# A change to a kernel

A Trainium2 kernel in raw Bass. Each change is traced through the code before it is run; then its result is given, and at the end why.

## The inputs

From the reference program:

~~~python
D_MODEL = 1024
BATCH = 1
SEQ = 1024
DEPTH = 1
DEC_BATCH = 8
DEC_SEQ = 1
PAST_LEN = 512
PAGE_SIZE = 128
HEAD_DIM = 64
DIL_GROUPS = ((128, 1), (512, 4), (2048, 16))
HEADS_PER_GROUP = 4
N_ATTN_HEADS = HEADS_PER_GROUP * len(DIL_GROUPS)
ATTN_W = N_ATTN_HEADS * HEAD_DIM
ATTN_OUT_W = HEADS_PER_GROUP * HEAD_DIM
STRIDE_STEPS = 128
CHUNK = 128
SG_GROUPS = 4
SG_GROUP_W = 128
SG_W = SG_GROUPS * SG_GROUP_W
D_FF = -(-8 * D_MODEL // (3 * 256)) * 256
IN_W = 3 * ATTN_W + 2 * SG_W + 2 * D_MODEL
EPS = 1e-6
SCALE = HEAD_DIM ** -0.5
NEG = -1e30
kernel_name = 'gated_dilated_attn_gmlp_decoder_step'
_drawn_inputs = setup_inputs
def setup_inputs(seed: int = 0) -> dict:
    key = jax.random.key(seed)
    ks = jax.random.split(key, 24)
    f32 = jnp.float32
    def nrm(k, shape, scale):
        return jax.random.normal(k, shape, f32) * scale
    def gain(k, shape):
        return 1.0 + 0.05 * jax.random.normal(k, shape, f32)
    cache_len = [min(w, PAST_LEN) for (w, _) in DIL_GROUPS]
    return {
        'x_prompt': nrm(ks[0], (BATCH, SEQ, D_MODEL), 1.0),
        'x_sample': nrm(ks[1], (DEC_BATCH, DEC_SEQ, D_MODEL), 1.0),
        'cache_win0': nrm(ks[2], (DEPTH, DEC_BATCH, cache_len[0], 2, HEADS_PER_GROUP, HEAD_DIM), 1.0),
        'cache_win1': nrm(ks[3], (DEPTH, DEC_BATCH, cache_len[1], 2, HEADS_PER_GROUP, HEAD_DIM), 1.0),
        'cache_win2': nrm(ks[4], (DEPTH, DEC_BATCH, cache_len[2], 2, HEADS_PER_GROUP, HEAD_DIM), 1.0),
        'g_mix_pre': gain(ks[5], (DEPTH, D_MODEL)),
        'g_mix_post': gain(ks[6], (DEPTH, D_MODEL)),
        'g_ffn_pre': gain(ks[7], (DEPTH, D_MODEL)),
        'g_ffn_post': gain(ks[8], (DEPTH, D_MODEL)),
        'w_in': nrm(ks[9], (DEPTH, D_MODEL, IN_W), D_MODEL ** -0.5),
        'ln_v_g': gain(ks[10], (DEPTH, SG_W)),
        'ln_v_b': nrm(ks[11], (DEPTH, SG_W), 0.02),
        'w_sg': nrm(ks[12], (DEPTH, SG_GROUPS, CHUNK, CHUNK), 0.5 * CHUNK ** -0.5),
        'b_sg': 1.0 + nrm(ks[13], (DEPTH, SG_GROUPS, CHUNK), 0.1),
        'w_proj_attn': nrm(ks[14], (DEPTH, ATTN_OUT_W, D_MODEL), ATTN_OUT_W ** -0.5),
        'w_proj_sg': nrm(ks[15], (DEPTH, SG_W, D_MODEL), SG_W ** -0.5),
        'w_out': nrm(ks[16], (DEPTH, D_MODEL, D_MODEL), D_MODEL ** -0.5),
        'w_gate': nrm(ks[17], (DEPTH, D_MODEL, D_FF), D_MODEL ** -0.5),
        'w_up': nrm(ks[18], (DEPTH, D_MODEL, D_FF), D_MODEL ** -0.5),
        'w_down': nrm(ks[19], (DEPTH, D_FF, D_MODEL), D_FF ** -0.5),
    }
def setup_inputs(seed=0):
    import zlib
    import numpy as np
    out = dict(_drawn_inputs(seed))
    spreads = {}
    factors = {'ln_v_b': 2.759}
    for name, (base, spread) in spreads.items():
        noise = np.random.default_rng([zlib.crc32(name.encode()), seed]).standard_normal(out[name].shape)
        drawn = base * np.exp(spread * noise) if base else spread * noise
        out[name] = __import__('jax').numpy.asarray(drawn.astype(out[name].dtype))
    for name, factor in factors.items():
        out[name] = (out[name] * factor).astype(out[name].dtype)
    return out
~~~

## The kernel

This version passes the check below. Parts that the changes do not touch are left out, as marked.

~~~python
from contextlib import ExitStack
import concourse.bass as bass
from concourse import mybir
ALU = mybir.AluOpType
ACT = mybir.ActivationFunctionType
F32 = mybir.dt.float32
F32R = mybir.dt.float32r
BF16 = mybir.dt.bfloat16
I32 = mybir.dt.int32
P = 128
D = 1024
KD = D // P
SEQ = 1024
NS = 8
NT = SEQ + NS
TG = NT // 3
HD = 64
SLOTS = 4
GROUPS = 3
AW = 768
SGW = 512
FF = 2816
KF = FF // P
U_COL, V_COL = 3 * AW, 3 * AW + SGW
GA_COL = 3 * AW + 2 * SGW
GB_COL = GA_COL + D
DIL = (1, 4, 16)
CKEYS = (128, 128, 32)
EPS = 1e-6
SCALE = HD ** -0.5
NEG = -1e30
STAGES = [("uv", 8, 8), ("qkv0", 9, 9), ("pb", 4, 8), ("gb0", 4, 4), ("qkv1", 9, 9), ("gb1", 4, 4),
          ("ga", 8, 8), ("pa", 2, 8), ("wo", 24, 0), ("ffn", 62, 80), ("tail", 6, 12)]
U0, M0 = {}, {}
_u = _m = 0
for _name, _nu, _nm in STAGES:
    U0[_name], M0[_name] = _u, _m
    _u += _nu
    _m += _nm
UNITS = _u
FG = 4
ROUNDS = KF // FG
RG = (0, 3 * P, 6 * P)
NG = (3 * P, 3 * P, NT - 6 * P)
UF = U0["ffn"] + 2
HEAD = [(0, 0, UF - 2), (0, 1, UF - 2), (1, 0, UF), (1, 1, UF), (1, 2, UF), (0, 2, UF + 2)]
# ... lines 47 to 52 stand in the diff
def rows_of(t):
    return P if t < 8 else NS
def gate_chunks(n):
    return range(0, KD) if n == 0 else range(5 * n + 3, 5 * n + 8)
def gates_done(n):
    return [c // KD for c in gate_chunks(n) if c % KD == KD - 1]
class Steps:
    def __init__(self, eng, sem):
        self.eng, self.sem, self.n, self.term = eng, sem, 0, 0
    def mark(self, ins):
        ins.then_inc(self.sem, 1)
        self.n += 1
    def link(self, ins):
        ins.then_inc(self.sem, 1)
        self.n += 1
        self.eng.wait_ge(self.sem, self.term + self.n)
    def enter(self, i, per):
        self.start, self.per, self.term = self.n, per, i * per
    def leave(self, rounds):
        assert self.n - self.start == self.per, (self.n - self.start, self.per)
        self.n, self.term = self.start + self.per * rounds, 0
def build(nc, A, O):
    ctx = ExitStack()
    sem = lambda name: ctx.enter_context(nc.semaphore(name))
    base = (nc.sbuf_base + 31) // 32 * 32
    RB = KD * NT * 4
    R = [base + RB * i for i in range(5)]
    W = base + 5 * RB
    R4 = base + 4 * RB
# ... lines 82 to 90 left out
    with ctx:
# ... lines 92 to 111 left out
        y2, _ = at("y2", [P, KD, NT], F32, R[3])
# ... lines 113 to 156 left out
        stat, _o = at("stat", [P, 64], F32, _o)
# ... lines 158 to 170 left out
        grow, _o = at("grow", [P, D], F32, _o)
        tA, _o = at("tA", [P, D], F32, _o)
        tB, _o = at("tB", [P, D], F32, _o)
# ... lines 174 to 180 left out
        tb = [(tA, tB, t1b), (t4a, t4b, t1a), (tA, tB, t1b)]
        tz = [at(f"tz{i}", [P, D], F32, R[1] + 4096 * i)[0] for i in range(3)]
        bank = [nc.alloc_psum_tensor(f"bank{i}", [P, 512], F32) for i in range(3)]
        psA = nc.alloc_psum_tensor("psA", [P, 512], F32)
        psB = nc.alloc_psum_tensor("psB", [P, 512], F32)
        psC = nc.alloc_psum_tensor("psC", [P, 512], F32)
        psT = [nc.alloc_psum_tensor(f"psT{i}", [P, 512], F32) for i in range(2)]
# ... lines 188 to 191 left out
        psZ = [psT, psR]
        psZ = [psZ[t % 2] for t in range(7)] + [bank[0:2], [bank[2], psC]]
# ... lines 194 to 225 left out
        xr_in, row_in = [sem(f"x_again{i}") for i in range(9)], sem("gain_row_landed")
# ... lines 227 to 232 left out
        z_turn, z_sq, z_v, z_sd, z_e, z_out = [sem("z_" + s) for s in ("turned", "squared", "var", "sd", "scaled", "stored")]
        z_s = [sem("z_done_dve"), sem("z_done_pool")]
# ... lines 235 to 237 left out
        tok = [slice(P * t, P * t + rows_of(t)) for t in range(9)]
# ... lines 239 to 241 left out
        def x_rows(t):
            return xn[:, t, :] if t < 8 else xs[0:NS, :]
# ... lines 244 to 247 left out
        def _(sp):
# ... lines 249 to 332 left out
            sp.wait_ge(s_oa, 2)
            sp.wait_ge(s_out, 48)
            sp.dma_start(xs[0:NS, :], x_s).then_inc(xr_in[8], 16)
            sp.dma_start(grow[:], A["g_mix_post"][0:1, :].broadcast_to([P, D])).then_inc(row_in, 16)
            for g in range(3):
                for h in range(2):
                    for q in range(4):
                        u = U0["wo"] + 8 * g + 4 * h + q
                        load_w(u, u % 2, chunks(A["w_out"][0], 256 * q, 2, 512 * h, 512), 2)
            wg, wu, wd = A["w_gate"][0], A["w_up"][0], A["w_down"][0]
            def load_pair(u, i, j):
                load_w(u, 0, chunks(wg, 0, 8, 512 * i + P * j, P), 8)
                load_w(u + 1, 1, chunks(wu, 0, 8, 512 * i + P * j, P), 8)
            def load_down(i):
                for j in range(4):
                    load_w(UF + 12 * i + 8 + j, j % 2,
                           wd[bass.ds(512 * i, 512), 256 * j:256 * j + 256].rearrange("(k p) c -> p k c", p=P), 4)
            for j, u in ((0, UF - 2), (1, UF), (0, UF + 2), (2, UF + 4), (3, UF + 6)):
                load_pair(u, 0, j)
            sp.wait_ge(x1_s, 9)
            sp.dma_start(grow[:], A["g_ffn_post"][0:1, :].broadcast_to([P, D])).then_inc(row_in, 16)
            load_down(0)
            with sp.Fori(1, ROUNDS) as i:
                for j in range(FG):
                    load_pair(UF + 12 * i + 2 * j, i, j)
                load_down(i)
            u = U0["tail"]
            for j in range(2):
                load_pair(u + 2 * j, ROUNDS, j)
# ... lines 362 to 372 stand in the diff
            sp.wait_ge(s_out, 48)
            sp.wait_ge(sgv_out, 16)
        @block.tensor
        def _(pe):
            mm = nc.tensor.matmul
            def turn(out, in_):
                k = in_.shape[0]
                return nc.tensor.transpose(out, in_, ident[0:k, 0:k])
            def product3(out, par, ws, hi, lo, k, tg, first, last):
                mm(out[:, 0:TG], w_hi[par][:, ws], hi[:, k, tgc[tg]], start=first, stop=False)
                mm(out[:, 0:TG], w_hi[par][:, ws], lo[:, k, tgc[tg]], start=False, stop=False)
                return mm(out[:, 0:TG], w_lo[par][:, ws], hi[:, k, tgc[tg]], start=False, stop=last)
            def job(m, par, b, tg, kc, width, hi, lo, out=None, wait=True, aside=None):
                if wait:
                    pe.wait_ge(free[tg], m + 1)
                for k in range(kc):
                    if aside and k in aside:
                        aside[k]()
                    ws = slice(width * k + P * b, width * k + P * b + P)
                    ins = product3(out or bank[tg], par, ws, hi, lo, k, tg, k == 0, k == kc - 1)
                return ins.then_inc(full[tg], 1)
            def unit(u, m, par, kc, hi, lo, before=None, after=None, aside=None):
                pe.wait_ge(w_lo_s, u + 1)
                mb_ = 8 // kc
                for b in range(mb_):
                    for tg in range(3):
                        if before and b == 0:
                            before(tg)
                        job(m + b, par, b, tg, kc, P * mb_, hi, lo, aside=aside(tg) if aside else None)
# ... lines 402 to 412 left out
            for step in (0, 1, 2, 3, "a", 4, "b", 5, 6, "c", 7, 8, "d", "e", "f"):
                if isinstance(step, str):
                    first_job("abcdef".index(step))
# ... lines 416 to 490 left out
            def attention(pair, U, M):
# ... lines 492 to 526 left out
                def pv(T, e):
# ... lines 528 to 536 left out
                    for kind, values in enumerate((near, far)):
                        for a, v in enumerate(values):
                            ins = mm(psS[e][0][:, 256 + HD * kind:256 + HD * kind + HD], prT[:, e, b, :], v,
# ... lines 540 to 600 left out
            def merge_step(pair, j, tg):
                if (j, tg) == (0, 1):
                    merge_near(pair)
                elif (j, tg) == (1, 0):
                    merge_place(pair)
                elif (j, tg) == (2, 1):
# ... lines 607 to 614 left out
            def sample_step(j, tg):
# ... lines 616 to 625 left out
                elif j == 5 and tg == 0:
# ... lines 627 to 634 left out
                elif j == 5 and tg == 1:
# ... lines 636 to 643 left out
                elif j == 6 and tg == 0:
# ... lines 645 to 684 left out
            def f_turn(g, k):
# ... lines 686 to 689 left out
                for i in range(3):
                    rows = rows_of(3 * g + i)
                    ins = turn(psT[k % 2][:, P * i:P * i + rows], tb[g][i][0:rows, P * k:P * k + P])
                ins.then_inc(f_t, 1)
            def wo_tile(g, h, q, i, par):
                t = 3 * g + i
                out = psY[h][i][0:rows_of(t), :]
# ... lines 697 to 702 left out
            for g in range(3):
                for n in range(8):
# ... lines 705 to 709 left out
                    for i in range(3):
                        if q == 0 and g:
                            pe.wait_ge(y_free[h], 3 * g - 2 + i)
                        elif q == 0 and h == 0:
# ... lines 714 to 717 left out
                        elif i == 2:
                            ins.then_inc(wo_unit, 1)
                        if g and (n, i) in F_TURNS:
                            f_turn(g - 1, F_TURNS.index((n, i)))
# ... lines 722 to 747 left out
                    pe.wait_ge(y_free[0], 7 + s)
                else:
                    wait_head(s - 3)
                f_job(bank[s % 3], u % 2, tg, ASIDE.get(s, {}))
            def gate_up(i, js):
                for j in js:
                    for e in range(2):
                        pe.wait_ge(w_lo_s, UF + 12 * i + 2 * j + e + 1)
                        for tg in range(3):
                            if isinstance(i, int) and i == 0 and (j, e) == (2, 0):
                                wait_head(9 + tg)
                            pe.wait_ge(free[tg], M0["ffn"] + 16 * i + 2 * j + e + 1)
                            f_job(bank[tg], e, tg)
            def down(i):
                for j in range(4):
                    pe.wait_ge(w_lo_s, UF + 12 * i + 8 + j + 1)
                    for b in range(2):
                        for tg in range(3):
                            if j == 0 and b == 0:
                                pe.wait_ge(ff_l, 12 * i + 9 + tg + 1)
                            pe.wait_ge(free[tg], M0["ffn"] + 16 * i + 8 + 2 * j + b + 1)
                            d_job(bank[tg], w_hi[j % 2], w_lo[j % 2], tg, 4,
                                  lambda k, b=b: slice(256 * k + P * b, 256 * k + P * b + P))
            gate_up(0, (2, 3))
            down(0)
            with pe.Fori(1, ROUNDS) as i:
                gate_up(i, range(FG))
                down(i)
            gate_up(ROUNDS, (0,))
# ... lines 777 to 783 stand in the diff
                ins.then_inc(z_turn, 1)
            for n, (kind, tg, b) in enumerate(TAIL):
                m = M0["tail"] + TAIL_AT[kind] + b
                if (kind, tg, b) == ("d", 1, 0):
                    z_turn_tile(0)
# ... lines 789 to 799 stand in the diff
                    k0, tg0, b0 = TAIL[n - 3]
                    pe.wait_ge(free[tg0], M0["tail"] + TAIL_AT[k0] + b0 + 2)
                if kind == "d":
                    pe.wait_ge(w_lo_s, U0["tail"] + 5 + b // 4)
                    if b == 0:
                        pe.wait_ge(ff_l, 12 * ROUNDS + 3 + tg + 1)
                    d_job(bank[n % 3], d_hi[b // 4], d_lo[b // 4], tg, 2,
                          lambda k, b=b: slice(512 * k + P * (b % 4), 512 * k + P * (b % 4) + P))
                else:
# ... lines 809 to 815 stand in the diff
        @block.scalar
        def _(act):
            fn = nc.scalar.activation
            act.dma_start(g_pre[:], A["g_mix_pre"][0:1, :].broadcast_to([P, D])).then_inc(gpre_in, 16)
            def split(u, par, m_used):
                act.wait_ge(w_in_s[par], 16 * (u // 2 + 1) if isinstance(u, int) else u)
                if m_used is not None:
                    act.wait_ge(full[2], m_used)
                fn(w_hi[par][:], w_raw[par][:], ACT.Copy).then_inc(w_hi_s, 1)
            def split_in(u0, per, i, j, m_used):
                u = u0 + j + 2
                par = u % 2
                if isinstance(i, int):
                    u += per * i
                    if u < UNITS:
                        split(u, par, m_used)
                    return
                act.wait_ge(w_in_s[par], 16 * (u // 2 + 1) + 8 * per * i)
                act.wait_ge(full[2], m_used)
                fn(w_hi[par][:], w_raw[par][:], ACT.Copy).then_inc(w_hi_s, 1)
            def square(t):
                src, rows = (xin[t], P) if t < 8 else (xins, NS)
                act.wait_ge(x_in[t], 16)
                if t >= 6:
                    act.wait_ge(x_sq, t - 5)
                fn(uv[0:rows, 2 + t % 6, 0:D], src[0:rows, :], ACT.Square, accum_out=stat[0:rows, t:t + 1]).then_inc(x_sq, 1)
            def x_high(t):
                n = P if t < 8 else NS
                act.wait_ge(x_t, t + 1)
                for a in range(2):
                    fn(h_hi[:, 4 * a:4 * a + 4, P * t:P * t + n], by4(psX[t % 2][a][:, :], n), ACT.Copy).then_inc(x_hi, 1)
# ... lines 847 to 850 left out
            def rms(t):
                rows = P if t < 8 else NS
                act.wait_ge(x_v, t + 1)
                fn(stat[0:rows, 18 + t:19 + t], stat[0:rows, 9 + t:10 + t], ACT.Sqrt).then_inc(x_sd, 1)
# ... lines 855 to 884 left out
            def qkv_copy(pair, j, tg):
# ... lines 886 to 891 left out
                elif j < 6:
# ... lines 893 to 901 left out
            def kv_copy(pair):
                for a in range(0, 10, 2):
                    act.wait_ge(kv_t, 10 * pair + a + 1)
                    out = vtok[:, 4 * a:4 * a + 4] if a < 6 else kst[:, 4 * (a - 6):4 * (a - 6) + 4]
                    fn(out, by4(psK[a % 4][:, :]), ACT.Copy).then_inc(kv_c[0], 1)
# ... lines 907 to 916 left out
            for j in range(9):
# ... lines 918 to 921 left out
                fn(stat[0:rows, 40:41], stat[0:rows, 39:40], ACT.Sqrt).then_inc(ln_sd, 1)
# ... lines 923 to 939 left out
            def attention(pair, U, M):
                def probs(T, e):
# ... lines 942 to 944 left out
                    for kind, cols in enumerate((slice(256 - n0, 256), slice(256, 256 + 2 * w))):
                        ins = fn(pr[:, e, cols], pr[:, e, cols], ACT.Exp, scale=SCALE, bias=st_at[:, kind, T, e:e + 1],
                                 accum_out=st_at[:, kind, T, 2 + e:3 + e])
                    ins.then_inc(at_p, 1)
                def copy0(T, e):
# ... lines 950 to 954 left out
                    fn(prT[:, e, 0:half, :], by4(psT[0][:, :])[:, 0:half], ACT.Copy).then_inc(at_c0, 1)
# ... lines 956 to 985 left out
            def merge_back(pair):
                for hh in range(2):
                    act.wait_ge(mg_o, 2 * pair + hh + 1)
                    fn(oaT[:, pair, 512 * hh:512 * hh + 512].rearrange("p (i r) -> p r i", r=4), by4(psR[hh][:, :]), ACT.Copy
                       ).then_inc(mg_done, 1)
            def merge_in(pair, j, tg):
                if (j, tg) == (0, 1):
                    merge_copy(pair)
                elif (j, tg) == (1, 1):
                    merge_exp(pair)
                elif (j, tg) == (2, 1):
# ... lines 997 to 1022 left out
            for j in range(8):
                for tg in range(3):
                    act.wait_ge(full[tg], M0["ga"] + j + 1)
                    fn(ga[:, j, tgc[tg]], bank[tg][:, 0:TG], ACT.Tanh, scale=0.5).then_inc(free[tg], 1)
                    if j == 5 and tg == 1:
                        act.wait_ge(s_ssr, 1)
                        fn(ssr[:, 0:312], ssr[:, 0:312], ACT.Exp, scale=SCALE, bias=stat[0:32, 53:54],
                           accum_out=stat[0:32, 54:55]).then_inc(s_exp, 1)
# ... lines 1031 to 1053 left out
            def y_first(g, i):
                t, rows, T = 3 * g + i, rows_of(3 * g + i), tb[g][i]
# ... lines 1056 to 1058 left out
                fn(T[0:rows, 512:D], bank[i][0:rows, :], ACT.Square, accum_out=stat[0:rows, i:i + 1])
                fn(T[0:rows, 0:512], bank[i][0:rows, :], ACT.Copy).then_inc(y_free[0], 1)
            def y_second(g):
                for i in range(3):
                    t, rows, T = 3 * g + i, rows_of(3 * g + i), tb[g][i]
                    act.wait_ge(y_full[1], t + 1)
                    act.wait_ge(y_free[0], t + 1)
                    fn(T[0:rows, 512:D], psY[1][i][0:rows, :], ACT.Square, accum_out=stat[0:rows, 3 + i:4 + i]).then_inc(y_sq, 1)
            def y_root(g):
                act.wait_ge(y_v, g + 1)
                fn(stat[:, 9:12], stat[:, 6:9], ACT.Sqrt, scale=1.0 / D, bias=stat[:, 62:63]).then_inc(y_sd, 1)
            def x1_square(g, i):
                t, rows = 3 * g + i, rows_of(3 * g + i)
                act.wait_ge(x1_s, t + 1)
                fn(tb[g][i][0:rows, :], x_rows(t), ACT.Square, accum_out=stat[0:rows, 15 + i:16 + i]).then_inc(x1_q, 1)
                act.wait_ge(x1_q, t + 1)
                fn(stat[0:rows, 18 + i:19 + i], stat[0:rows, 15 + i:16 + i], ACT.Sqrt, scale=1.0 / D, bias=stat[0:rows, 62:63]
                   ).then_inc(x1_sd, 1)
            def f_scale(g, i):
                t, rows = 3 * g + i, rows_of(3 * g + i)
                act.wait_ge(x1_r, t + 1)
                fn(tb[g][i][0:rows, :], x_rows(t), ACT.Copy, scale=stat[0:rows, 21 + i:22 + i]).then_inc(f_tok, 1)
# ... lines 1081 to 1164 left out
                u = UF + 12 * i + j + 2
                act.wait_ge(w_in_s[j % 2], 16 * ((UF + j + 2) // 2 + 1) + 96 * i)
                act.wait_ge(full[2], m + 1)
                fn(w_hi[j % 2][:], w_raw[j % 2][:], ACT.Copy).then_inc(w_hi_s, 1)
            def ffn_round(i, first):
                for j in range(first, FG):
                    m = M0["ffn"] + 16 * i + 2 * j
                    for tg in range(3):
                        silu(m, tg, bank[tg], 12 * i + 3 * j + tg - 2)
                    split_ff(i, 2 * j, m)
                    for tg in range(3):
                        a_high(m + 1, j, tg)
                    split_ff(i, 2 * j + 1, m + 1)
                for j in range(4):
                    split_ff(i, 8 + j, M0["ffn"] + 16 * i + 8 + 2 * j + 1)
            ffn_round(0, 2)
            with act.Fori(1, ROUNDS) as i:
                ffn_round(i, 0)
            M, G = M0["tail"], 12 * ROUNDS
            for tg in range(3):
                silu(M, tg, bank[tg], G + tg - 2)
            split_ff(ROUNDS, 0, M)
            for tg in range(3):
                a_high(M + 1, 0, tg)
            split_ff(ROUNDS, 1, M + 1)
            def split_down(j):
                act.wait_ge(w_in_s[j], 16 * ((U0["tail"] + 4) // 2 + 1))
                fn(d_hi[j][:], w_raw[j][:], ACT.Copy).then_inc(w_hi_s, 1)
            def at_bank(job):
# ... lines 1194 to 1221 stand in the diff
        def _(dve):
            v = nc.vector
            st = Steps(dve, dve_s)
            for tg in range(3):
                dve.sem_inc(free[tg], 1)
            dve.sem_inc(at_gu, 2)
            v.memset(stat[:, 62:63], EPS)
            def lo_split(u, par):
                dve.wait_ge(w_hi_s, u + 1)
                v.tensor_tensor(w_lo[par][:], w_raw[par][:], w_hi[par][:].bitcast(F32), ALU.subtract).then_inc(w_lo_s, 1)
            def lo_in(u0, per, i, j):
                par = (u0 + j) % 2
                u = u0 + j + 2 + per * i
                if not isinstance(u, int) or u < UNITS:
                    lo_split(u, par)
            def x_low(t):
                n = P if t < 8 else NS
                for a in range(2):
                    dve.wait_ge(x_hi, 2 * t + a + 1)
                    hi = h_hi[:, 4 * a:4 * a + 4, P * t:P * t + n].bitcast(F32)
                    ins = v.tensor_tensor(h_lo[:, 4 * a:4 * a + 4, P * t:P * t + n], by4(psX[t % 2][a][:, :], n), hi, ALU.subtract)
                    if a == 0:
                        st.link(ins)
                ins.then_inc(x_lo, 1)
            def mean_square(t):
                rows = P if t < 8 else NS
                dve.wait_ge(x_sq, t + 1)
                v.tensor_scalar(stat[0:rows, 9 + t:10 + t], stat[0:rows, t:t + 1], 1.0 / D, EPS, ALU.mult, ALU.add
                                ).then_inc(x_v, 1)
            mean_square(0)
            for t in range(9):
                src, rows = (xin[t], P) if t < 8 else (xins, NS)
                dve.wait_ge(x_sd, t + 1)
                st.link(v.reciprocal(stat[0:rows, 27 + t:28 + t], stat[0:rows, 18 + t:19 + t]))
# ... lines 1256 to 1258 left out
                v.tensor_scalar(src[0:rows, :], src[0:rows, :], stat[0:rows, 27 + t:28 + t], None, ALU.mult).then_inc(x_h, 1)
# ... lines 1260 to 1265 left out
            st.link(v.tensor_single_scalar(iom[:], iot[:], 3, ALU.bitwise_and))
            v.tensor_scalar(m_far[:, 1, :], iom[:], 0.0, NEG, ALU.is_gt, ALU.mult).then_inc(far_s, 1)
# ... lines 1268 to 1270 left out
            def kv_copy(pair):
                if pair:
                    dve.wait_ge(kv_d, 16 * 26)
                for a in range(1, 10, 2):
# ... lines 1275 to 1277 left out
                    v.tensor_copy(out, by4(psK[a % 4][:, :])[:, 0:n]).then_inc(kv_c[1], 1)
            dve.wait_ge(small_in, 96)
            for c in range(9):
                n = P if c < 8 else NS
                dve.wait_ge(ln_t, c + 1)
                st.link(v.bn_stats(stat[0:n, 30:36], psT[0][0:n, :]))
                st.link(v.bn_aggr(stat[0:n, 36:38], stat[0:n, 30:36]))
                v.tensor_scalar(stat[0:n, 39:40], stat[0:n, 37:38], EPS, None, ALU.add).then_inc(ln_var, 1)
                dve.wait_ge(ln_sd, c + 1)
                st.link(v.reciprocal(stat[0:n, 41:42], stat[0:n, 40:41]))
                if c:
                    dve.wait_ge(ln_mix, c)
                st.link(v.tensor_scalar(vt[0:n, :], psT[0][0:n, :], stat[0:n, 36:37], stat[0:n, 41:42], ALU.subtract, ALU.mult))
                st.link(v.tensor_tensor(vt[0:n, :], vt[0:n, :], lnvg[0:n, :], ALU.mult))
                v.tensor_tensor(vt[0:n, :], vt[0:n, :], lnvb[0:n, :], ALU.add).then_inc(ln_n, 1)
                dve.wait_ge(ln_n, c + 1)
                if c == 8:
                    for g in range(4):
                        st.link(v.tensor_scalar(vw[:, P * g:P * g + P], vt[0:NS, P * g:P * g + P], w00[:, g:g + 1],
                                                w00[:, 4 + g:5 + g], ALU.mult, ALU.add))
# ... lines 1298 to 1301 left out
                if c < 8:
                    st.link(v.tensor_tensor(mixt[:], by4(psA[:, :]), bsg[:], ALU.add))
                    v.tensor_tensor(mixt[:], mixt[:], uv[:, 0:4, cols], ALU.mult).then_inc(ln_o, 1)
                else:
                    v.tensor_tensor(mixt[:, :, 0:n], by4(psA[:, :], n), uv[:, 0:4, cols], ALU.mult).then_inc(ln_o, 1)
# ... lines 1307 to 1316 left out
            def attention(pair, U, M):
                def maxima(T, e):
# ... lines 1319 to 1322 left out
                    v.memset(stat[:, 63:64], 0.0)
                    def add_max(out, in0, in1, accum):
                        return v.tensor_tensor_reduce(out, in0, in1, 1.0, NEG, ALU.add, ALU.max, accum)
                    st.mark(add_max(pr[:, e, 256:256 + 2 * w].rearrange("p (g i) -> p g i", g=2),
                                    psS[e][1][:, 0:2 * w].rearrange("p (g i) -> p g i", g=2), m_far[:, :, 256 - w:256],
                                    mx[:, e, 1:2]))
                    st.link(add_max(pr[:, e, 256 - n0:256], psS[e][0][:, 256 - n0:256], m_far[:, 0, 256 - n0:256],
                                    mx[:, e, 0:1]))
                    v.tensor_scalar(st_at[:, :, T, e], mx[:, e, :], -SCALE, None, ALU.mult).then_inc(at_m, 1)
                def copy1(T, e):
# ... lines 1333 to 1337 left out
                    v.tensor_copy(prT[:, e, half:nb, :], by4(psT[1][:, :])[:, 0:nb - half]).then_inc(at_c1, 1)
                def gated(q):
                    part = mb[:, 4 * pair + q // 3, tgc[q % 3]]
                    dve.wait_ge(free[q % 3], M + q // 3 + 2)
                    v.scalar_tensor_tensor(part, gt[:, q % 2, :], 1.0, part, ALU.add, ALU.mult).then_inc(at_gu, 1)
# ... lines 1343 to 1376 left out
            def merge_weights(pair):
                dve.wait_ge(mg_p, 2 * pair + 1)
                st.link(v.tensor_copy(sn[:].rearrange("p t c -> p (t c)"), psC[:, 0:32]))
                st.link(v.tensor_tensor(wt[:, 0], sn[:, :, 0:2], st_at[:, 1, :, 0:2], ALU.min))
                st.mark(v.tensor_tensor(wt[:, 1], wt[:, 0], sn[:, :, 0:2], ALU.subtract))
                v.tensor_tensor(wt[:, 2], wt[:, 0], st_at[:, 1, :, 0:2], ALU.subtract).then_inc(mg_r, 1)
            def merge_sum(pair):
                dve.wait_ge(mg_e, pair + 1)
                st.mark(v.tensor_tensor(wt[:, 0], wt[:, 1], sn[:, :, 2:4], ALU.mult))
                st.link(v.tensor_tensor(wt[:, 3], wt[:, 2], st_at[:, 1, :, 2:4], ALU.mult))
                st.link(v.tensor_tensor(wt[:, 0], wt[:, 0], wt[:, 3], ALU.add))
                st.link(v.reciprocal(wt[:, 3], wt[:, 0]))
                st.mark(v.tensor_tensor(wt[:, 1], wt[:, 1], wt[:, 3], ALU.mult))
                st.link(v.tensor_tensor(wt[:, 2], wt[:, 2], wt[:, 3], ALU.mult))
                def spread(kind, t0, n):
                    return wt[:, 1 + kind, t0:t0 + n, :].rearrange("p t e -> p (t e)").unsqueeze(2).broadcast_to([P, 2 * n, HD])
                def heads(x):
                    return x.rearrange("p t (e d) -> p (t e) d", e=2)
                st.mark(v.tensor_tensor(heads(ob[:, 1]), heads(ob[:, 1]), spread(1, 0, 8), ALU.mult))
                dve.wait_ge(mg_p, 2 * pair + 2)
                for a in range(2):
                    ins = v.tensor_tensor(heads(ob[:, 0, 4 * a:4 * a + 4]),
                                          psT[a][:, :].rearrange("p (t d) -> p t d", d=HD), spread(0, 4 * a, 4), ALU.mult)
                    if a == 0:
                        st.mark(ins)
                st.link(ins)
                v.tensor_tensor(ob[:, 1], ob[:, 1], ob[:, 0], ALU.add).then_inc(mg_w, 1)
# ... lines 1404 to 1415 left out
            st.link(v.memset(qz[:], 0.0))
            for p in range(2):
                for e in range(2):
                    hd = slice(HD * e, HD * e + HD)
                    st.link(v.tensor_copy(qz[hd, p, :, :, e], sqkv[hd, p, 0:3, :]))
# ... lines 1421 to 1430 left out
            def k_scores(kk):
# ... lines 1432 to 1437 left out
                v.tensor_tensor(kq[0:ck, kk % 2, :], kraw[0:ck, kk % 2, :], qb[0:ck, kk % 2, :], ALU.mult).then_inc(s_kq, 1)
                dve.wait_ge(s_kq, kk + 1)
                v.tensor_reduce(sst[0:ck, 0, 32 * g + 4 * n:32 * g + 4 * n + 4],
                                kq[0:ck, kk % 2, :].rearrange("p (s d) -> p s d", d=HD), mybir.AxisListType.X, ALU.add
# ... lines 1442 to 1444 left out
            for j in range(8):
# ... lines 1446 to 1449 left out
                if j == 5:
# ... lines 1451 to 1454 left out
                    st.link(v.tensor_copy(ssr[:, 0:288], psC[0:32, 0:288]))
                    st.link(v.tensor_tensor(ssr[:, 288:312], psC[0:32, 288:312], smask[:].rearrange("p g n -> p (g n)"), ALU.add))
                    st.link(v.reduce_max(stat[0:32, 55:56], ssr[:, 0:312], mybir.AxisListType.X))
                    v.tensor_scalar(stat[0:32, 53:54], stat[0:32, 55:56], -SCALE, None, ALU.mult).then_inc(s_ssr, 1)
                    dve.wait_ge(s_exp, 1)
                    st.link(v.reciprocal(stat[0:32, 56:57], stat[0:32, 54:55]))
                    v.tensor_scalar(ssr[:, 0:312], ssr[:, 0:312], stat[0:32, 56:57], None, ALU.mult).then_inc(s_pn, 1)
# ... lines 1462 to 1478 left out
            def merge_product(k):
# ... lines 1480 to 1483 left out
                v.scalar_tensor_tensor(pt[:, 2 * (k % 2), :], ga[:, m, tgc[tg]], 1.0, bank[tg][:, 0:TG], ALU.add, ALU.mult
                                       ).then_inc(free[tg], 1)
            merge_product(0)
            for k in range(24):
# ... lines 1488 to 1493 left out
                v.scalar_tensor_tensor(pt[:, 2 * (k % 2) + 1, :], pt[:, 2 * (k % 2), :], 0.5, mb[:, m, tgc[tg]], ALU.mult, ALU.add
# ... lines 1495 to 1500 left out
            def y_var(g):
                dve.wait_ge(y_sq, 3 * g + 3)
                v.tensor_tensor(stat[:, 6:9], stat[:, 0:3], stat[:, 3:6], ALU.add).then_inc(y_v, 1)
            def y_factor(g):
                dve.wait_ge(y_sd, g + 1)
                st.link(v.reciprocal(stat[:, 12:15], stat[:, 9:12]))
            def x1_term(g, i):
                t, rows, T = 3 * g + i, rows_of(3 * g + i), tb[g][i]
                if t == 0:
                    dve.wait_ge(row_in, 16)
                r = stat[0:rows, 12 + i:13 + i]
                st.mark(v.scalar_tensor_tensor(T[0:rows, 0:512], T[0:rows, 0:512], r, grow[0:rows, 0:512], ALU.mult, ALU.mult))
                v.scalar_tensor_tensor(T[0:rows, 512:D], psY[1][i][0:rows, :], r, grow[0:rows, 512:D], ALU.mult, ALU.mult
                                       ).then_inc(y_free[1], 1)
            def x1_add(g, i):
                t, rows, T = 3 * g + i, rows_of(3 * g + i), tb[g][i]
                dve.wait_ge(xr_in[t], 16)
                dve.wait_ge(y_free[1], t + 1)
                v.tensor_tensor(x_rows(t), x_rows(t), T[0:rows, :], ALU.add).then_inc(x1_s, 1)
            def x1_factor(g, i):
                t, rows = 3 * g + i, rows_of(3 * g + i)
                dve.wait_ge(x1_sd, t + 1)
                v.reciprocal(stat[0:rows, 21 + i:22 + i], stat[0:rows, 18 + i:19 + i]).then_inc(x1_r, 1)
            def f_low(g, k):
                dve.wait_ge(f_h, 8 * g + k + 1)
                v.scalar_tensor_tensor(f_lo[g][:, k, :], psT[k % 2][:, 0:NG[g]], gains[:, k:k + 1],
                                       f_hi[g][:, k, :].bitcast(F32), ALU.mult, ALU.subtract).then_inc(f_l, 1)
            def product(m, tg, src):
                dve.wait_ge(full[tg], m + 1)
                dve.wait_ge(free[tg], m + 1)
                v.tensor_tensor(sg[:, tgf[tg]], src[:, 0:NG[tg]], sg[:, tgf[tg]], ALU.mult).then_inc(free[tg], 1)
            def y2_add(m, c, tg, src, first=False):
                dve.wait_ge(full[tg], m + 1)
                part = y2[:, c, tgf[tg]]
                if first:
                    v.tensor_copy(part, src[:, 0:NG[tg]]).then_inc(free[tg], 1)
                else:
                    v.tensor_tensor(part, part, src[:, 0:NG[tg]], ALU.add).then_inc(free[tg], 1)
# ... lines 1539 to 1592 left out
            lo_out(29)
            lo_out(30)
            head_product(11)
            lo_out(31)
            def ffn_round(i, first):
                for j in range(first, FG):
                    lo_split(UF + 12 * i + 2 * j + 2, 0)
                    for tg in range(3):
                        product(M0["ffn"] + 16 * i + 2 * j + 1, tg, bank[tg])
                    lo_split(UF + 12 * i + 2 * j + 3, 1)
                for j in range(4):
                    for b in range(2):
                        for tg in range(3):
                            y2_add(M0["ffn"] + 16 * i + 8 + 2 * j + b, 2 * j + b, tg, bank[tg],
                                   isinstance(i, int) and i == 0)
                    lo_split(UF + 12 * i + 8 + j + 2, j % 2)
            ffn_round(0, 2)
            with dve.Fori(1, ROUNDS) as i:
                ffn_round(i, 0)
            M, U = M0["tail"], U0["tail"]
            lo_split(U + 2, 0)
            for tg in range(3):
                product(M + 1, tg, bank[tg])
            lo_split(U + 3, 1)
            def lo_down(j):
                dve.wait_ge(w_hi_s, U + 5 + j)
                v.tensor_tensor(d_lo[j][:], w_raw[j][:], d_hi[j][:].bitcast(F32), ALU.subtract).then_inc(w_lo_s, 1)
            def at_bank(job):
                return bank[TAIL.index(job) % 3]
# ... lines 1622 to 1668 stand in the diff
            st = Steps(pool, pool_s)
            st.link(g_.memset(ident[:], 0.0))
            g_.affine_select(out=ident[:], in_=ident[:], compare_op=ALU.not_equal, fill=1.0, base=0, pattern=[[-1, P]],
                             channel_multiplier=1).then_inc(ident_s, 1)
            pool.wait_ge(gpre_in, 16)
            for t in range(9):
                src, rows = (xin[t], P) if t < 8 else (xins, NS)
                pool.wait_ge(x_sq, t + 1)
                g_.tensor_tensor(src[0:rows, :], src[0:rows, :], g_pre[0:rows, :], ALU.mult).then_inc(x_g, 1)
            pool.wait_ge(small_in, 96)
            for g in range(4):
                g_.affine_select(out=wsg[:, g, :], in_=wsg[:, g, :], compare_op=ALU.is_ge, fill=0.0, base=0,
                                 pattern=[[-1, P]], channel_multiplier=1).then_inc(tril_s, 1)
            def keep(t, base_, pattern, mult):
                return g_.affine_select(out=t, in_=t, compare_op=ALU.is_ge, fill=NEG, base=base_, pattern=pattern,
                                        channel_multiplier=mult)
            g_.iota(iot[:], pattern=[[-1, 256]], base=P, channel_multiplier=1).then_inc(iota_s, 1)
            st.link(g_.memset(m_far[:, 0, :], 0.0))
            st.link(keep(m_far[:, 0, :], P, [[-1, 256]], 1))
            st.link(keep(m_far[:, 0, :], 0, [[1, 256]], -1))
            pool.wait_ge(far_s, 1)
            keep(m_far[:, 1, :], P, [[-1, 256]], 1).then_inc(masks_s, 1)
            pool.wait_ge(kv_d, 16 * 52)
            pool.wait_ge(at_pv, 32)
            st.link(g_.memset(smask[:], 0.0))
            st.link(g_.affine_select(out=smask[:], in_=smask[:], compare_op=ALU.is_ge, fill=NEG, base=0,
                                     pattern=[[0, 3], [-4, NS]], channel_multiplier=1))
            g_.affine_select(out=smask[:], in_=smask[:], compare_op=ALU.is_ge, fill=NEG, base=3,
                             pattern=[[0, 3], [4, NS]], channel_multiplier=-1).then_inc(masks_s, 1)
            for k in range(24):
                pool.wait_ge(m_h, k + 1)
                g_.tensor_tensor(m_lo[:, k // 3, tgc[k % 3]], pt[:, 2 * (k % 2) + 1, :],
                                 m_hi[:, k // 3, tgc[k % 3]].bitcast(F32), ALU.subtract).then_inc(m_l, 1)
            def a_low(j, tg, g3):
                pool.wait_ge(ff_h, g3 + 1)
                g_.tensor_tensor(a_lo[:, j, tgf[tg]], sg[:, tgf[tg]], a_hi[:, j, tgf[tg]].bitcast(F32),
                                 ALU.subtract).then_inc(ff_l, 1)
            for n, (j, tg, u) in enumerate(HEAD):
                a_low(j, tg, n)
            for j in range(2, FG):
                for tg in range(3):
                    a_low(j, tg, 3 * j + tg)
            with pool.Fori(1, ROUNDS) as i:
                for j in range(FG):
                    for tg in range(3):
                        a_low(j, tg, 12 * i + 3 * j + tg)
# ... lines 1715 to 1721 stand in the diff
                a_low(1, tg, 12 * ROUNDS + 3 + tg)
                if tg:
# ... lines 1724 to 1730 stand in the diff
_OUTS = [("y_prompt", (1, SEQ, D)), ("y_sample", (NS, 1, D)),
         ("kv_prompt_g0", (1, 1, 128, 2, 4, HD)), ("kv_prompt_g1", (1, 1, 512, 2, 4, HD)),
         ("kv_prompt_g2", (1, 1, 1024, 2, 4, HD)), ("kv_sample_g0", (1, NS, 1, 2, 4, HD)),
         ("kv_sample_g1", (1, NS, 1, 2, 4, HD)), ("kv_sample_g2", (1, NS, 1, 2, 4, HD)),
         ("sg_v_sample", (1, NS, 1, SGW))]
def kernel(**inputs):
    import numpy as _np
    import concourse.bacc as _bacc
    from concourse.bass_utils import run_bass_kernel_spmd as _run
    nc = _bacc.Bacc("TRN2", target_bir_lowering=False, num_devices=1)
    arrays, A, O = {}, {}, {}
    for name in _INS:
        a = _np.ascontiguousarray(inputs[name])
        arrays[f"in_{name}"] = a
        A[name] = nc.dram_tensor(f"in_{name}", a.shape, mybir.dt.from_np(a.dtype), kind="ExternalInput").ap()
    for name, shape in _OUTS:
        O[name] = nc.dram_tensor(f"out_{name}", shape, F32, kind="ExternalOutput").ap()
    build(nc, A, O)
    r = _run(nc, [arrays], core_ids=[0])
    return tuple(r.results[0][f"out_{name}"] for name, _ in _OUTS)
~~~

## The check

Each version is built for the chip and then run in the instruction-level simulator with its race detector on. The run must end, and the outputs must be finite and agree with the reference within bounds. A version can fail by a data race, a semaphore race, a deadlock, NaN or inf, wrong values, a read of memory that it has not written, or a refusal by the build. The simulator fills memory that was never written with NaN and refuses most reads of bytes that still belong to an earlier tile.

## Change 1, to the kernel above

~~~diff
--- before.py
+++ after.py
@@ -47,6 +47,7 @@
 TAIL = ([("g", 0, 0), ("u", 0, 0), ("g", 1, 0)] + [("d", 0, b) for b in range(8)] + [("u", 1, 0)]
         + [("d", 1, b) for b in range(8)] + [("g", 2, 0), ("u", 2, 0)] + [("d", 2, b) for b in range(8)])
 TAIL_AT = {"g": 2, "u": 3, "d": 4}
+Z_ORDER = (0, 1, 2, 3, 4, 5, 8, 6, 7)
 def head_at(s):
     j, tg, u = HEAD[s // 2]
     return j, tg, u + s % 2, 2 * sum(1 for x in HEAD[:s // 2] if x[1] == tg) + s % 2
@@ -362,11 +363,11 @@
             for j in range(2):
                 load_w(u + 4 + j, j, chunks(wd, 512 * ROUNDS, 2, 512 * j, 512), 2)
             yp = O["y_prompt"][0].rearrange("(t p) d -> t p d", p=P)
-            for t in range(9):
-                if t == 7:
-                    sp.wait_ge(z_s[0], 1)
+            for t in Z_ORDER:
+                if t >= 7:
+                    sp.wait_ge(z_s[0], 9 - t)
                 else:
-                    sp.wait_ge(z_s[1], min(t + 1, 8))
+                    sp.wait_ge(z_s[1], t + 1)
                 sp.dma_start(yp[t] if t < 8 else O["y_sample"].rearrange("b s d -> (b s) d"), x_rows(t)).then_inc(z_out, 16)
             sp.wait_ge(z_out, 144)
             sp.wait_ge(kv_d, 16 * 52)
@@ -777,7 +778,7 @@
             def z_turn_tile(t):
                 pe.wait_ge(free[t // 3], M0["tail"] + 13)
                 if 2 <= t < 7:
-                    pe.wait_ge(z_e, t - 1)
+                    pe.wait_ge(z_e, t - 1 if t < 6 else 5)
                 rows = rows_of(t)
                 for k in range(KD):
                     ins = turn(psZ[t][k // 4][0:rows, P * (k % 4):P * (k % 4) + P], y2[:, k, tok[t]])
@@ -789,11 +790,10 @@
                     z_turn_tile(1)
                 elif (kind, tg, b) == ("d", 1, 5):
                     z_turn_tile(2)
+                elif (kind, tg, b) == ("u", 2, 0):
+                    z_turn_tile(3)
                 elif (kind, tg, b) == ("d", 2, 0):
-                    z_turn_tile(3)
                     z_turn_tile(4)
-                elif (kind, tg, b) == ("d", 2, 6):
-                    z_turn_tile(5)
                 if n < 3:
                     pe.wait_ge(free[n], M0["tail"] + 3)
                 else:
@@ -809,7 +809,7 @@
                     par = "gu".index(kind)
                     pe.wait_ge(w_lo_s, U0["tail"] + 3 + par)
                     f_job(bank[n % 3], par, tg)
-            for t in (6, 7, 8):
+            for t in (5, 8, 6, 7):
                 z_turn_tile(t)
         def by4(ps, n=P):
             return ps.rearrange("p (k n) -> p k n", k=4)[:, :, 0:n]
@@ -1194,28 +1194,31 @@
                 return bank[TAIL.index(job) % 3]
             def z_square(t):
                 rows = rows_of(t)
-                act.wait_ge(z_turn, t + 1)
+                act.wait_ge(z_turn, Z_ORDER.index(t) + 1)
                 for a in range(2):
                     c = 24 + 5 * (t % 3) + a
-                    fn(y2[0:rows, 4 * a:4 * a + 4, P * min(t, 7):P * min(t, 7) + P], by4(psZ[t][a][0:rows]), ACT.Square,
+                    fn(y2[0:rows, 4 * a:4 * a + 4, P * (t if t < 8 else 5):P * (t if t < 8 else 5) + P], by4(psZ[t][a][0:rows]), ACT.Square,
                        accum_out=stat[0:rows, c:c + 1]).then_inc(z_sq, 1)
             def z_root(t):
                 rows, c = rows_of(t), 24 + 5 * (t % 3)
-                act.wait_ge(z_v, t + 1)
+                act.wait_ge(z_v, Z_ORDER.index(t) + 1)
                 fn(stat[0:rows, c + 3:c + 4], stat[0:rows, c + 2:c + 3], ACT.Sqrt, scale=1.0 / D, bias=stat[0:rows, 62:63]
                    ).then_inc(z_sd, 1)
             for tg in range(3):
                 silu(M + 2, tg, at_bank(("g", tg, 0)), G + 3 + tg - 2)
                 if tg == 0:
                     split_down(0)
+                elif tg == 2:
+                    z_square(3)
                 a_high(M + 3, 1, tg)
                 if tg == 0:
                     split_down(1)
-                else:
-                    for t in (3 * tg - 3, 3 * tg - 2, 3 * tg - 1):
+                elif tg == 1:
+                    for t in (0, 1, 2):
                         z_square(t)
                         z_root(t)
-            for t in (6, 7, 8):
+            z_root(3)
+            for t in (4, 5, 8, 6, 7):
                 z_square(t)
                 z_root(t)
         @block.vector
@@ -1622,47 +1625,74 @@
             def y2_last(tg, bs):
                 for b in bs:
                     y2_add(M + 4 + b, b, tg, at_bank(("d", tg, b)))
-            def z_scaled(t):
+            def z_var(t):
                 rows, c = rows_of(t), 24 + 5 * (t % 3)
-                T = [tA, tB][t % 2] if t < 6 else tz[t - 6]
-                dve.wait_ge(z_sq, 2 * t + 2)
+                dve.wait_ge(z_sq, 2 * Z_ORDER.index(t) + 2)
                 v.tensor_tensor(stat[0:rows, c + 2:c + 3], stat[0:rows, c:c + 1], stat[0:rows, c + 1:c + 2], ALU.add
                                 ).then_inc(z_v, 1)
-                dve.wait_ge(z_sd, t + 1)
-                st.link(v.reciprocal(stat[0:rows, c + 4:c + 5], stat[0:rows, c + 3:c + 4]))
-                if t == 0:
-                    dve.wait_ge(row_in, 32)
-                if 2 <= t < 6:
-                    dve.wait_ge(z_s[1], t - 1)
-                for a in range(2):
-                    ins = v.scalar_tensor_tensor(T[0:rows, 512 * a:512 * a + 512], psZ[t][a][0:rows, :], stat[0:rows, c + 4:c + 5],
-                                                 grow[0:rows, 512 * a:512 * a + 512], ALU.mult, ALU.mult)
-                    if a == 0:
-                        st.mark(ins)
-                ins.then_inc(z_e, 1)
+            def z_half(t, a):
+                rows, c, n = rows_of(t), 24 + 5 * (t % 3), Z_ORDER.index(t)
+                T = [tA, tB][t % 2] if t < 6 else tz[t - 6]
+                if a == 0:
+                    dve.wait_ge(z_sd, n + 1)
+                    st.link(v.reciprocal(stat[0:rows, c + 4:c + 5], stat[0:rows, c + 3:c + 4]))
+                    if t == 0:
+                        dve.wait_ge(row_in, 32)
+                    if 2 <= t < 6:
+                        dve.wait_ge(z_s[1], t - 1)
+                ins = v.scalar_tensor_tensor(T[0:rows, 512 * a:512 * a + 512], psZ[t][a][0:rows, :], stat[0:rows, c + 4:c + 5],
+                                             grow[0:rows, 512 * a:512 * a + 512], ALU.mult, ALU.mult)
+                if a == 0:
+                    st.mark(ins)
+                else:
+                    ins.then_inc(z_e, 1)
+            def z_scaled(t):
+                z_half(t, 0)
+                z_half(t, 1)
+            def z_sum(t):
+                dve.wait_ge(z_e, Z_ORDER.index(t) + 1)
+                v.tensor_tensor(x_rows(t), x_rows(t), tz[t - 6][0:rows_of(t), :], ALU.add).then_inc(z_s[0], 1)
             product(M + 3, 0, at_bank(("u", 0, 0)))
             lo_down(0)
             lo_down(1)
             y2_last(0, range(8))
             product(M + 3, 1, at_bank(("u", 1, 0)))
             y2_last(1, range(0, 3))
-            z_scaled(0)
+            z_var(0)
             y2_last(1, range(3, 4))
-            z_scaled(1)
-            y2_last(1, range(4, 8))
+            z_half(0, 0)
+            y2_last(1, range(4, 5))
+            z_half(0, 1)
+            z_var(1)
+            y2_last(1, range(5, 6))
+            z_half(1, 0)
+            y2_last(1, range(6, 7))
+            z_half(1, 1)
+            y2_last(1, range(7, 8))
+            z_var(2)
             z_scaled(2)
+            z_var(3)
             product(M + 3, 2, at_bank(("u", 2, 0)))
-            y2_last(2, range(0, 3))
-            z_scaled(3)
+            y2_last(2, range(0, 2))
+            z_half(3, 0)
+            y2_last(2, range(2, 3))
+            z_half(3, 1)
             y2_last(2, range(3, 5))
-            z_scaled(4)
-            y2_last(2, range(5, 8))
+            z_var(4)
+            y2_last(2, range(5, 7))
+            z_half(4, 0)
+            y2_last(2, range(7, 8))
+            z_half(4, 1)
+            z_var(5)
             z_scaled(5)
+            z_var(8)
+            z_scaled(8)
+            z_var(6)
+            z_sum(8)
             z_scaled(6)
+            z_var(7)
             z_scaled(7)
-            dve.wait_ge(z_e, 8)
-            v.tensor_tensor(x_rows(7), x_rows(7), tz[1][:], ALU.add).then_inc(z_s[0], 1)
-            z_scaled(8)
+            z_sum(7)
         @block.gpsimd
         def _(pool):
             g_ = nc.gpsimd
@@ -1715,7 +1745,7 @@
             for tg in range(3):
                 a_low(0, tg, 12 * ROUNDS + tg)
             def z_add(t):
-                pool.wait_ge(z_e, t + 1)
+                pool.wait_ge(z_e, Z_ORDER.index(t) + 1)
                 T = [tA, tB][t % 2] if t < 6 else tz[t - 6]
                 g_.tensor_tensor(x_rows(t), x_rows(t), T[0:rows_of(t), :], ALU.add).then_inc(z_s[1], 1)
             for tg in range(3):
@@ -1724,7 +1754,6 @@
                     for t in range(3 * tg - 3, 3 * tg):
                         z_add(t)
             z_add(6)
-            z_add(8)
 _INS = ["x_prompt", "x_sample", "cache_win0", "cache_win1", "cache_win2", "g_mix_pre", "g_mix_post", "g_ffn_pre",
         "g_ffn_post", "w_in", "ln_v_g", "ln_v_b", "w_sg", "b_sg", "w_proj_attn", "w_proj_sg", "w_out", "w_gate",
         "w_up", "w_down"]
~~~

### Trace

1. Hunks in order.
 - `Z_ORDER` = (0,1,2,3,4,5,8,6,7) is added; index(8)=6, index(6)=7, index(7)=8.
 - SP: the output stores follow this order, with new waits on `z_s[0]` and `z_s[1]`.
 - PE: `z_turn_tile` waits on `z_e` with 5 for t=6. Tile 3 moves in front of job ("u",2,0), and tile 5 moves behind all jobs. The last turns are 5, 8, 6, 7.
 - ACT: the `z_turn` and `z_v` thresholds go through the index. Tile 8's square dump moves from y2 columns of tile 7 to those of tile 5. `z_square(3)` comes before the last `a_high`, and `z_root(3)` after it.
 - DVE: `z_scaled` is split into `z_var` and `z_half`, interleaved with `y2_last`; `z_sum` now covers tiles 8 and 7.
 - Pool: the `z_add` threshold goes through the index, and `z_add(8)` is gone.

2. Do all engines produce in the order that the index assumes? PE turns 0 and 1 before d1b0, 2 before d1b5, 3 before u2, 4 before d2b0, then 5, 8, 6, 7. ACT squares and roots 0,1,2, square 3, root 3, then 4,5,8,6,7. DVE `z_var` runs 0,1,2,3,4,5,8,6,7, and the second halves, which raise `z_e`, run in the same order. For tile 8 the thresholds are `z_turn` 7, `z_sq` 14, `z_v` 7, `z_sd` 7, `z_e` 7; for tile 7 they are 9, 18, 9, 9, 9. Every count names its own tile.

3. PSUM slots. Even tiles to 6 use psT and odd ones to 5 use psR; 7 has bank0 and bank1, 8 has bank2 and psC. Turn 3 into psR waits `z_e` >= 2, tile 1's second half. Turn 4 waits 3 (tile 2), turn 5 waits 4 (tile 3), turn 6 waits 5 (tile 4, the former user of psT). The squares precede those reads through `z_v` and `z_sd`. The right reader has left in each case.

4. Does turn 8, now before 6 and 7, overwrite a live bank? TAIL index 29 is d2b7, in bank 29%3=2. `pe.wait_ge(free[t // 3], M0["tail"] + 13)` is free[2] here. With the initial increment of 1 and 12 jobs in the stage, +13 is reached after `y2_last(2, range(7, 8))` has read bank2. Turn 7 writes bank0 and bank1 (last users d2b5 and d2b6) under the same wait, while tile 8 is read from bank2 and psC, which are different banks. No collision follows.

5. Does turn 3 read finished y2? It waits free[1] >= M0+13, after `y2_last(1, range(7, 8))`. Turns 4 and 5 read columns of group 1 as well, under the same condition.

6. Can the square dump destroy data not yet turned? Tile 8 writes y2 rows 0:8, columns 640:768, the former place of tile 5. Turn 5 is before turn 8, and ACT waits `z_turn` >= 7. The earlier dump of `z_square(5)` on the same bytes has completed, because `z_root(5)` waited for `z_v` 6, which follows `z_sq` 12. Columns of tile 7 are left alone until its own square.

7. Scratch columns of `stat`. Tile 8 shares 34..38 with tile 5.
 - 34 and 35: ACT writes them after `z_v` 6, when `z_var(5)` has read them.
 - 36: DVE writes it after `z_sd` 6, waited for in `z_half(5, 0)`.
 - 37: `z_root(8)` waits `z_v` 7, later than the linked reciprocal of tile 5.
 - 38: `reciprocal` of tile 8 overwrites what `z_half(5, 1)` reads as scalar, and no wait on `z_e` 6 stands between. Is that open? The reciprocal waits `z_sd` 7, which needs `z_v` 7, the completion of `z_var(8)`'s add, issued on DVE behind `z_half(5, 1)`. The Trainium skill's VectorE page says the next op starts when the pipeline empties, unless not held; its warning is about reading fresh results, whereas here an entire ACT round trip separates an old read from the write. The hazard closes.
 Tile 3 on columns 24..28: `z_square(3)` comes after `z_v` 1, `z_var(3)` after `z_sd` 1, and the reciprocal after `z_sd` 4, which through turn 3 is later than `z_e` 2. Tiles 6 and 7 follow 3 and 4 likewise.

8. Deadlock, first trips. `z_var(0)` needs `z_sq` 2, given by ACT after `a_high(M + 3, 1, 1)`, whose product DVE has issued. `z_half(0, 1)` comes after d1b4, which PE issued before turn 2. Turn 2 waits `z_e` 1, then d1b5 is issued. `y2_last(1, range(5, 6))` stands after `z_half(0, 1)`, so there is no cycle. `z_half(1, 0)` needs `z_v` 2, raised before it.

9. Middle. Turn 3 waits for `z_e` 2 and the add of d1b7, both before `z_var(2)`. `z_scaled(2)` needs `z_s[1]` 1; Pool gives it after a_low(1,1). `z_var(3)` needs `z_sq` 8. ACT reaches `z_square(3)` after silu of g2, and g2 is issued before turn 3; the square stands before `a_high(M + 3, 1, 2)`, which needs DVE's product of u2 behind `z_var(3)`. That placement breaks the possible circle. `z_root(3)` after `a_high` is needed only by `z_half(3, 0)`, later than the product. Pool reaches a_low(1,2) after `z_add(2)`, that is `z_e` 3, raised before the product. PE turns 4 at `z_e` 3, then d2b0 gets its low half. No engine waits for something behind it.

10. End. `z_var(4)` needs turn 4 only. PE runs d2b0..b7 without turns, with banks freed by the `y2_last` calls, except d2b1's, freed by ACT's silu of g2, and d2b2's, freed by DVE's product of u2. `z_half(4, 1)` gives 5. Turn 5 needs 4, turn 8 needs free[2], turn 6 needs 5. `z_scaled(5)` needs `z_s[1]` 4, from `z_add(3)` after `z_e` 4. `z_var(6)` needs turn 6 and `z_root(8)`, whose `z_v` 7 is already raised; `z_var(7)` is the same one tile on. All are reached.

11. tA and tB: tile t waits `z_s[1]` >= t-1, which Pool raises in order 0..6. tz[2] at R[1]+8192 is written earlier than before, but after `z_sd` 7, therefore after turn 8 and every PE job before it in program order; those jobs had waited for the final `ff_l`. Old operands in R[1] are finished.

12. `z_sum(8)`: `dve.wait_ge(z_e, 7)` covers the fresh tz[2], and only DVE adds to `xs` now, so removing `z_add(8)` avoids a double addition. `z_sum(7)` waits 9. SP: tile 8 waits `z_s[0]` 9-8=1, tile 7 waits 2, tile 6 waits `z_s[1]` 7, the total of seven Pool adds (0..6). `z_out` still reaches 9*16=144. The dve_s chain keeps one link and one mark per tile.

13. Operands are of the former kinds, with 8-row slices starting at partition 0. The forecast is a pass. The riskiest new access is the early handling of tile 8: its square dump is closed by `act.wait_ge(z_turn, Z_ORDER.index(t) + 1)`, and its column 38 by `dve.wait_ge(z_sd, n + 1)`.

Verdict before the run: it passes the check (chance of passing: 90 in 100).

### Result

The version passed the check. It also gave the right result on a Trainium2 chip.

## Why change 1 passed

A near version failed with a data race:

~~~text
RaceCondition: Single-core race (core 0)
WRITE(y2_76) without proper synchronization with prior op READ(y2_76) which is PE instruction #9580, but this WRITE is only synchronized with PE instructions through #9569.
Prior Instruction I-8085 :  PE Matmult out=[dt.float32@bank0_set+256:[[512, 128], [1, 128]]] in=[dt.float32@ident_122_set:[[128, 128], [1, 128]], dt.float32@y2_76_set+2960:[[8256, 128], [1, 128]]] start_tensor_calc=True stop_tensor_calc=True is_transpose=True tile_size=(128, 128) tile_position=(0, 0) 
[cut]
~~~

From that version to this one:

~~~diff
--- before.py
+++ after.py
@@ -1198,5 +1198,5 @@
                 for a in range(2):
                     c = 24 + 5 * (t % 3) + a
-                    fn(y2[0:rows, 4 * a:4 * a + 4, P * min(t, 7):P * min(t, 7) + P], by4(psZ[t][a][0:rows]), ACT.Square,
+                    fn(y2[0:rows, 4 * a:4 * a + 4, P * (t if t < 8 else 5):P * (t if t < 8 else 5) + P], by4(psZ[t][a][0:rows]), ACT.Square,
                        accum_out=stat[0:rows, c:c + 1]).then_inc(z_sq, 1)
             def z_root(t):
~~~

The fragile place is the square dump of tile 8. `Z_ORDER` now turns 8 before 6 and 7, so when `act.wait_ge(z_turn, Z_ORDER.index(t) + 1)` passes with 7, columns 896:1024 of `y2` are still input for turn 7.

The passing line sends the dump to `P * (t if t < 8 else 5)`, columns 640:768. Turn 5 is the sixth increment of `z_turn`, so 7 covers it, and tile 5's own dump finished before `z_v` 6.

The near version kept `min(t, 7)`. Its message names a transpose reading `y2` at 2960 = 2·1032 + 896, which is k = 2 of tile 7, into bank0+256, the first bank of `psZ[7]`. The printed part of the message does not name the unordered write, but the only line that differs changes only where the square of tile 8 dumps on rows 0:8, and with it changed the version passes. The numbers fit: from #9569 as the last transpose of turn 8, eight of turn 6 and three of turn 7 give #9580.

In the kernel before the change the same `min(t, 7)` was safe, because turn 7 preceded turn 8 and `z_square(8)` waited for `z_turn` 9. The rule comes from the code and the message: a count orders a write only behind the turns already included in that count.

The trace in hindsight. The forecast was right. Step 6 decided it: it took the dump's target as columns 640:768, placed turn 5 before turn 8, and noted that tile 7's columns stay untouched until its own square. Recounting the thresholds 7, 14, 7, 7, 7 for tile 8, bank 29 % 3 = 2, and nine stores giving 144 confirms them. Step 11 rested partly on a guess, since what else lies in R[1] stands in left-out lines; the simulator pass settles that doubt for the race check. It likewise settles the open question of step 7 about column 38 there. On the chip only the right result of that run is known.

To carry over. When tiles are reordered behind a counting semaphore, check every scratch write into a buffer that later tiles still read: no tile's read of the bytes chosen may still be open at that write, which here the count waited for has to show.
